# A change to a kernel

A Trainium2 kernel in raw Bass. Each change is traced through the code before it is run; then its result is given, and at the end why.

## The inputs

From the reference program:

~~~python
D_MODEL = 1024
BATCH = 1
SEQ = 512
DEPTH = 2
DEC_BATCH = 8
DEC_SEQ = 16
PAST_LEN = 1024
CHUNK = 64
N_MIXERS = 2
N_GLA_LAYERS = (DEPTH + 1) // 2
N_GDN_LAYERS = DEPTH // 2
DEEPNORM_ALPHA = (2.0 * DEPTH) ** 0.25
DEEPNORM_BETA = (8.0 * DEPTH) ** -0.25
LN_EPS = 1e-5
RMS_EPS = 1e-6
L2_EPS = 1e-6
FFN_RES = 0.5
GLA_HEADS = 4
GLA_DK = D_MODEL // 2 // GLA_HEADS
GLA_DV = D_MODEL // GLA_HEADS
GLA_GATE_RANK = 16
GLA_GATE_TAU = 16.0
GLA_QK_W = GLA_HEADS * GLA_DK
GLA_V_W = GLA_HEADS * GLA_DV
GLA_IN = 2 * GLA_QK_W + 2 * GLA_V_W
GDN_HEAD_DIM = 128
GDN_QK_HEADS = D_MODEL // GDN_HEAD_DIM
GDN_V_HEADS = 2 * GDN_QK_HEADS
GDN_KEY_W = GDN_QK_HEADS * GDN_HEAD_DIM
GDN_VAL_W = GDN_V_HEADS * GDN_HEAD_DIM
GDN_CONV = 4
GDN_CONV_DIM = 2 * GDN_KEY_W + GDN_VAL_W
GDN_IN = GDN_CONV_DIM + GDN_VAL_W + 2 * GDN_V_HEADS
D_FF = ((8 * D_MODEL // 3 + 127) // 128) * 128
kernel_name = 'hybrid_gla_gdn_macaron_stream_step'
~~~

The reference program's inputs, by name, type and shape:

~~~text
x_prompt: float32 [1, 512, 1024]
x_sample: float32 [8, 16, 1024]
state_gla: float32 [8, 1, 4, 128, 256]
state_gdn: float32 [8, 1, 16, 128, 128]
state_gdn_conv: float32 [8, 1, 3, 4096]
ln_g: float32 [2, 3, 1024]
ln_b: float32 [2, 3, 1024]
ffn1_w_gu: float32 [2, 1024, 5632]
ffn1_w_d: float32 [2, 2816, 1024]
ffn2_w_gu: float32 [2, 1024, 5632]
ffn2_w_d: float32 [2, 2816, 1024]
gla_w_in: float32 [1, 1024, 3072]
gla_w_a1: float32 [1, 1024, 16]
gla_w_a2: float32 [1, 16, 512]
gla_b_a: float32 [1, 512]
gla_norm_g: float32 [1, 256]
gla_w_o: float32 [1, 1024, 1024]
gdn_w_in: float32 [1, 1024, 6176]
gdn_conv_w: float32 [1, 4, 4096]
gdn_a_log: float32 [1, 16]
gdn_dt_bias: float32 [1, 16]
gdn_norm_g: float32 [1, 128]
gdn_w_o: float32 [1, 2048, 1024]
~~~

## The kernel

This version passes the check below. Parts that the changes do not touch are left out, as marked.

~~~python
from contextlib import ExitStack
import numpy as np
import concourse.bass as bass
from concourse import mybir
F32 = mybir.dt.float32
F32R = mybir.dt.float32r
U32 = mybir.dt.uint32
ALU = mybir.AluOpType
ACT = mybir.ActivationFunctionType
P = 128
D = 1024
KT = D // P
SEQ = 512
STREAMS, SLEN = 8, 16
TOK = SEQ + STREAMS * SLEN
TT = TOK // P
HALF = TOK // 2
PT = SEQ // P
# ... lines 19 to 24 left out
GLA_CHUNK = 64
NCK = SEQ // GLA_CHUNK
# ... lines 27 to 31 left out
HIST = CONV - 1
XPW = HIST + SEQ + STREAMS * (HIST + SLEN)
# ... lines 34 to 41 left out
CH_GLA = GLA_HEADS * 6 + KT
CH_GDN = 2 * (GDN_KH // 2 * 6 + KT)
N_CHUNKS = sum({"ffn": CH_FFN, "gla": CH_GLA, "gdn": CH_GDN}[kind] for kind, _ in PLAN)
C_ID, C_ONES, C_L128, C_L64, C_L16, C_NEG128, C_NEG16, C_BO16 = (P * i for i in range(8))
# ... lines 46 to 51 stand in the diff
    row, col = t[:, None], t[None, :]
    out = np.zeros((P, N_CONST), np.float32)
    out[:, C_ID:C_ID + P] = row == col
    out[:, C_ONES:C_ONES + P] = 1.0
    for at, n in ((C_L128, P), (C_L64, GLA_CHUNK), (C_L16, SLEN)):
        out[:, at:at + P] = (row <= col) & (row // n == col // n)
    out[:, C_NEG128:C_NEG128 + P] = np.where(out[:, C_L128:C_L128 + P] > 0, 0.0, NEG)
    out[:, C_NEG16:C_NEG16 + P] = np.where(out[:, C_L16:C_L16 + P] > 0, 0.0, NEG)
    out[:, C_BO16:C_BO16 + P] = row // SLEN == col // SLEN
    for lv in range(LEVELS):
        s = 2 ** lv
        lower = (row // (2 * s) == col // (2 * s)) & ((row // s) % 2 == 1) & ((col // s) % 2 == 0)
# ... lines 64 to 69 stand in the diff
    with ExitStack() as ctx:
        def sb(name, shape, dt=F32):
            return ctx.enter_context(nc.sbuf_tensor(name, shape, dt))
        x = sb("x", [P, KT, TOK])
# ... lines 74 to 80 left out
        cs = sb("cs", [P, N_CONST])
        lnc = sb("lnc", [P, DEPTH * 3, 2, KT])
        nrm = sb("nrm", [P, 4])
# ... lines 84 to 86 left out
        hist = sb("hist", [P, GDN_KH, 4 * STREAMS * HIST])
        newh = sb("newh", [P, GDN_KH, 4 * (STREAMS + 1) * HIST])
        work = sb("work", [P, 16384])
        gem = ctx.enter_context(nc.psum_tensor("gem", [P, 2, 2, 512], F32))
        msc = ctx.enter_context(nc.psum_tensor("msc", [P, 4, 512], F32))
        def view(at, *shape):
            n = int(np.prod(shape))
            v = work[:, at:at + n]
            if len(shape) == 1:
                return v
            names = "abcd"[:len(shape)]
            return v.rearrange(f"p ({' '.join(names)}) -> p {' '.join(names)}",
                               **{k: s for k, s in zip(names[1:], shape[1:])})
        def const(at, n=P):
            return cs[:, at:at + n]
        ident, ones = const(C_ID), const(C_ONES)
# ... lines 103 to 109 left out
            def at(self, step, j=0):
                return (number(step) * self.per + (j + 1 + self.before)) * self.by
# ... lines 112 to 134 left out
        def load_start(sp):
# ... lines 136 to 139 left out
            for dst, src in ((cs[:], consts), (lnc[:], ln_cols), (nrm[:], norm_cols)):
                sp.dma_start(dst, src).then_inc(inputs_loaded.sem, inputs_loaded.by)
        N_IN = 3
        def pe_tile(pe, T, par, kts, rh, rl, before=None):
# ... lines 144 to 269 left out
        def dve_down(dve, ph, b_down, scale, stats):
            def body(i):
                for par in range(2):
# ... lines 273 to 275 left out
                    dve.scalar_tensor_tensor(out=halves(xt), in0=halves(xt), scalar=scale, in1=slot(par),
                                             op0=ALU.mult, op1=ALU.add).then_inc(evacuated[par].sem, 1)
# ... lines 278 to 285 left out
                    else:
                        dve.wait_ge(sum_ready.sem, sum_ready.at(k - 1, 1))
                        dve.tensor_tensor(zsum, zsum, xt, ALU.add).then_inc(sum_ready.sem, sum_ready.by)
                        dve.wait_ge(sq_ready.sem, sq_ready.at(k))
                        dve.tensor_tensor(zsqs, zsqs, zsq, ALU.add).then_inc(sum_ready.sem, sum_ready.by)
# ... lines 291 to 331 left out
        def dve_ln(dve, ph):
# ... lines 333 to 342 left out
            dve.tensor_scalar(tmp5, tmp5, 0.0, eps, ALU.max, ALU.add).then_inc(stat_step.sem, stat_step.by)
# ... lines 344 to 385 left out
        pair = [flat[:, 0:TOK], flat[:, 2 * 512:2 * 512 + TOK]]
        def tiles5(ap):
            return ap.rearrange("p (t n) -> p t n", t=TT)
        def col(t, n=P):
            return slice(t * n, (t + 1) * n)
        def bc(ap, n):
            return ap.unsqueeze(2).broadcast_to([P, ap.shape[1], n])
# ... lines 393 to 396 left out
        def pe_tile_parts(pe, T, par, parts, need=None):
# ... lines 398 to 418 left out
        def pe_projection(pe, b_down, ready, last_step):
            def down(i):
                for par in range(2):
# ... lines 422 to 426 left out
                    pe_tile(pe, tile(b_down, 2, i, par), par, KT, hh, hl, before=need)
# ... lines 428 to 440 left out
        a_ket = view(12 * TOK, TT, P)
        a_att = view(13 * TOK, TT, P)
        a_vt = view(14 * TOK, TT, 2 * P)
        a_lah = view(16 * TOK, TT, P)
# ... lines 445 to 451 stand in the diff
        a_rank = view(10 * TOK, TOK)
        a_abs = view(8 * TOK, 2, 512)
        a_w1 = view(18 * TOK, KT, RANK)
        a_w2 = view(18 * TOK + 128, 512)
        a_b = view(18 * TOK + 640, 512)
        a_ss, a_std = small[:, 40:45], small[:, 48:53]
# ... lines 458 to 464 stand in the diff
        a_sst = Signal("gla_state_stored", per=2, by=16)
        GLA_ORDER = (4, 5, 0, 1, 2, 3)
        def gla_tile(i, j):
            return tile(base["gla", 0] + 4, 6, i, GLA_ORDER.index(j))
        def pe_gla(pe, occ):
# ... lines 470 to 482 left out
            for t in range(TT):
# ... lines 484 to 486 left out
                pe.matmul(bank, a_rank[0:RANK, col(t)], a_w2[0:RANK, :], start=True, stop=False)
# ... lines 488 to 491 left out
            def body(i, last=False):
                h = i
                def parts(a, b):
                    for n in range(a, b):
                        j = GLA_ORDER[n // KT]
                        if not (last and j < 4):
                            pe_tile_parts(pe, gla_tile(i, j), n // KT % 2, [n % KT])
# ... lines 499 to 520 left out
                for n in range(NCK):
# ... lines 522 to 528 left out
                    if n >= 2:
                        pe.wait_ge(gla["state"].sem, gla["state"].at(h, n - 2))
                    pe.matmul(msc[:, 2 + c, 0:2 * P], a_ket[rows, t, :], a_vt[rows, t, :],
                                     start=True, stop=True)\
                       .then_inc(gla["u_mm"].sem, gla["u_mm"].by)
                    if n == 0:
                        pe.wait_ge(gla["s_zero"].sem, gla["s_zero"].at(h))
                    else:
                        pe.wait_ge(gla["state"].sem, gla["state"].at(h, n - 1))
                    pe.matmul(msc[rows, t % 2, 0:2 * P], a_qd[:, n * GLA_CHUNK:(n + 1) * GLA_CHUNK], a_s,
                                     start=False, stop=True, skip_group_check=True)\
                       .then_inc(gla["o_mm"].sem, gla["o_mm"].by)
                    if n < 7:
                        parts(16 + 3 * n, 19 + 3 * n)
                pe.wait_ge(a_sld.sem, a_sld.at(h))
                pe.wait_ge(gla["state"].sem, gla["state"].at(h, NCK - 1))
                for d in range(2):
                    for s in range(STREAMS):
                        c0 = SEQ + s * SLEN
                        mm = pe.matmul(msc[:, 2, d * P + s * SLEN:d * P + (s + 1) * SLEN], a_sin[:, s, d, :],
                                       a_qd[:, c0:c0 + SLEN], start=True, stop=True)
                mm.then_inc(gla["qs_mm"].sem, gla["qs_mm"].by)
                parts(37, 40)
                pe.wait_ge(gla["o"].sem, gla["o"].at(h, PT - 2))
                pe.wait_ge(gla["qs"].sem, gla["qs"].at(h))
                pe.matmul(msc[:, 0, 0:2 * P], a_att[:, PT, :], a_vt[:, PT, :], start=True, stop=True,
                          skip_group_check=True)
                for d in range(2):
                    mm = pe.matmul(msc[:, 0, d * P:(d + 1) * P], a_f[:, d, :], ident, start=False, stop=True,
# ... lines 558 to 575 stand in the diff
                    for t in range(TT):
                        mm = pe.transpose(pair[d][:, col(t)], a_o[:, t, d * P:(d + 1) * P], ident)
                    mm.then_inc(gla["og_mm"].sem, gla["og_mm"].by)
            gla_loop(pe, body)
            pe_projection(pe, b + GLA_HEADS * 6, gla["split"], GLA_HEADS - 1)
        def v_tile(i, j):
            return tile(base["gla", 0], 6, i, j)
# ... lines 583 to 586 left out
        def act_gla(act, occ):
# ... lines 588 to 609 left out
            def body(i, last=False):
# ... lines 611 to 622 left out
                act.dma_start(a_sin.rearrange("p s d n -> p s (d n)"), gla_s[h]).then_inc(a_sld.sem, a_sld.by)
                act.wait_ge(gla["v_mm"].sem, gla["v_mm"].at(h, 0))
                act.copy(a_vt[:, :, 0:P], tiles5(pair[1])).then_inc(gla["v"].sem, gla["v"].by)
                act.wait_ge(gla["v_mm"].sem, gla["v_mm"].at(h, 1))
                act.copy(a_vt[:, :, P:2 * P], tiles5(pair[0])).then_inc(gla["v"].sem, gla["v"].by)
# ... lines 628 to 634 left out
                act.copy(a_ket, tiles5(pair[0])).then_inc(gla["ke"].sem, gla["ke"].by)
                tile_out(1)
                for n in range(NCK):
                    if n % 2:
                        act.wait_ge(gla["o_mm"].sem, gla["o_mm"].at(h, n))
# ... lines 640 to 642 left out
                act.wait_ge(gla["qs_mm"].sem, gla["qs_mm"].at(h))
                act.copy(a_f, msc[:, 2, 0:2 * P].rearrange("p (d n) -> p d n", d=2)).then_inc(gla["qs"].sem, gla["qs"].by)
                tile_out(4)
                act.wait_ge(gla["mid"].sem, gla["mid"].at(h))
                act.copy(a_o[:, PT, :], msc[:, 0, 0:2 * P]).then_inc(gla["o"].sem, gla["o"].by)
                for t in range(TT):
# ... lines 649 to 651 left out
                    ins = act.activation(a_sq, a_o[:, t, :], ACT.Square, accum_out=a_ss[:, t:t + 1])
                    ins.then_inc(gla["sq"].sem, 1)
# ... lines 654 to 656 left out
                act.wait_ge(gla["s_new"].sem, gla["s_new"].at(h, 1))
                act.dma_start(gla_s_out[h], a_sin.rearrange("p s d n -> p s (d n)")).then_inc(a_sst.sem, a_sst.by)
# ... lines 659 to 662 left out
        def dve_gla(dve, occ):
# ... lines 664 to 670 left out
            def body(i, last=False):
# ... lines 672 to 675 left out
                dve.tensor_copy(a_bs, pair[0]).then_inc(gla["bs"].sem, gla["bs"].by)
# ... lines 677 to 697 left out
                dve.memset(a_s, 0.0).then_inc(gla["s_zero"].sem, gla["s_zero"].by)
                dve.copy_predicated(a_att[:, 0:PT, :], over_tiles(const(C_L64), PT).bitcast(U32),
                                    tiles5(pair[1])[:, 0:PT, :])
                dve.copy_predicated(a_att[:, PT, :], const(C_L16).bitcast(U32), pair[1][:, SEQ:TOK])\
                   .then_inc(gla["att"].sem, gla["att"].by)
                for n in range(NCK):
                    dve.wait_ge(gla["u_mm"].sem, gla["u_mm"].at(h, n))
                    dve.wait_ge(gla["o_mm"].sem, gla["o_mm"].at(h, n))
                    end = (n + 1) * GLA_CHUNK - 1
                    if n == 0:
                        dve.wait_ge(gla["s_zero"].sem, gla["s_zero"].at(h))
                    else:
                        dve.wait_ge(gla["state"].sem, gla["state"].at(h, n - 1))
                    dve.scalar_tensor_tensor(out=a_s, in0=a_s, scalar=a_e[:, end:end + 1],
                                                    in1=msc[:, 2 + n % 2, 0:2 * P], op0=ALU.mult, op1=ALU.add)\
                       .then_inc(gla["state"].sem, gla["state"].by)
# ... lines 714 to 731 stand in the diff
                dve.wait_ge(gla["std"].sem, gla["std"].at(h))
                dve.reciprocal(a_std, a_std).then_inc(gla["rs"].sem, gla["rs"].by)
                dve.wait_ge(gla["rs"].sem, gla["rs"].at(h))
                dve.tensor_tensor(a_o, a_o, bc(a_std, 2 * P), ALU.mult).then_inc(gla["on"].sem, gla["on"].by)
                for d in range(2):
                    dve.wait_ge(gla["og_mm"].sem, gla["og_mm"].at(h, d))
                    dve.wait_ge(evacuated[d].sem, evacuated[d].at(half(gla_tile(i, 4 + d))))
                    if d:
                        dve.wait_ge(gla["split"].sem, gla["split"].at(h, 0))
                    dve.scalar_tensor_tensor(out=a_og, in0=pair[d], scalar=nrm[:, d:d + 1], in1=a_z[d],
                                                    op0=ALU.mult, op1=ALU.mult)\
                       .then_inc(gla["og"].sem, gla["og"].by)
# ... lines 744 to 747 left out
        def split_hidden(dve, src, slot_pair, d, step, S):
            to = slot_pair * 2 + d
            k = step * 2 + (d + (0 if S is gla else 2 * GLA_HEADS))
            dve.wait_ge(S["og"].sem, S["og"].at(step, d))
            dve.tensor_copy(hh[:, to, :], src).then_inc(split_hi.sem, 1)
            dve.wait_ge(split_hi.sem, k + 1)
            dve.tensor_tensor(hl[:, to, :], src, hh[:, to, :].bitcast(F32), ALU.subtract)\
               .then_inc(S["split"].sem, S["split"].by)
        NU = 2 * TT
        d_in = [view(j * TOK, TOK) for j in range(4)]
        d_xp, d_acc = view(4 * TOK, XPW), view(4 * TOK + XPW, XPW)
        AT = 4 * TOK + 2 * XPW
        d_qk = view(AT + TOK, TOK)
        d_qt = view(AT, TT, P)
        d_z = [view(AT, TOK), d_qk]
        AT += 2 * TOK
        d_kq = view(AT, 2, TOK)
        AT += 2 * TOK
        d_kt = view(AT, TT, P)
        AT += TOK
        d_vt = view(AT, 2, TT, P)
        AT += 2 * TOK
        d_at = view(AT, NU, P)
        AT += NU * P
        d_og = [view(AT - NU * P, TOK), view(AT - NU * P + TOK, TOK)]
        d_U = view(AT, NU, P)
        AT += NU * P
        d_dt = view(AT, NU, P)
        d_o = view(AT, TT, 2, P)
# ... lines 777 to 783 stand in the diff
        d_s = view(AT, 2, P)
        assert AT + 2 * P <= 16384
        d_sqs = small[:, 64:64 + P]
# ... lines 787 to 790 left out
        d_egs = gq[:, at2:at2 + STREAMS * GDN_VH].rearrange("p (s h) -> p s h", s=STREAMS)
        at2 += STREAMS * GDN_VH
        d_hq = gq[:, at2:at2 + NQ * TT * 2].rearrange("p (a t h) -> p a t h", a=NQ, t=TT)
        at2 += NQ * TT * 2
        d_hegs = gq[:, at2:at2 + STREAMS * 2].rearrange("p (s h) -> p s h", s=STREAMS)
        at2 += STREAMS * 2
        d_ss, d_rs = gq[:, at2:at2 + NU], gq[:, at2 + NU:at2 + 2 * NU]
        d_os, d_ors = gq[:, at2 + 2 * NU:at2 + 3 * NU], gq[:, at2 + 3 * NU:at2 + 4 * NU]
        at2 += 4 * NU
# ... lines 800 to 807 left out
            return d_hq[:, GN.index(name), t, v:v + 1]
        gdn = {n: Signal("gdn_" + n, per=p) for n, p in dict(
            ab_mm=1, gates=7, gact=5, cum_mm=1, cact=3, copied=1, zero=1, cum=1, neg=1, conv_h=1,
# ... lines 811 to 821 stand in the diff
        hist_stored = Signal("hist_stored", by=16)
        Z_PARTS = 4 * KT
        LEVEL_PARTS = {1: (18, 19), 2: (19, 24), 3: (24, 26), 4: (26, 26), 5: (26, 30), 6: (30, 32)}
        SEQ_PARTS = ((32, 33, 34, 35), (35, 35, 36, 37), (37, 37, 38, 39), (39, 39, 40, 40))
        CHAINS = ((slice(0, 4), 0, LEVELS), (slice(4, 8), 2, LEVELS), (slice(8, 10), 0, STREAM_LEVELS))
# ... lines 827 to 830 left out
        def unit(v, t):
            return 4 * v + t if t < PT else 8 + v
# ... lines 833 to 838 left out
        for lv, c, us, bank, n in chain_items():
# ... lines 840 to 845 left out
        def pe_gdn(pe, occ):
# ... lines 847 to 853 left out
            for t in range(TT):
                for k in range(KT):
                    mm = pe.matmul(msc[:, 0, t * 32:(t + 1) * 32], x[:, k, col(t)], d_wab[:, k, :],
# ... lines 857 to 860 left out
            for t in range(TT):
                pe.matmul(msc[:, 1, t * 16:(t + 1) * 16], const(C_L128 if t < PT else C_L16), d_gq[:, 0, t, :],
                          start=True, stop=True)
            for t in range(TT):
                pe.matmul(msc[:, 2, t * 16:(t + 1) * 16], ones if t < PT else const(C_BO16), d_gq[:, 0, t, :],
                          start=True, stop=True)
            for s in range(STREAMS):
                mm = pe.matmul(msc[:, 3, s * 16:(s + 1) * 16],
                               cs[:, C_M8 + s:C_M8 + s + 1].broadcast_to([P, P]), d_gq[:, 0, PT, :],
# ... lines 870 to 874 left out
            def body(hf, i, last=False):
                s = i + 4 * hf
                def parts(a, b):
                    for n in range(Z_PARTS if last else 0, 6 * KT):
# ... lines 879 to 885 stand in the diff
                pe.wait_ge(conv_act.sem, conv_act.at(s * 4 + 1))
                transposes(pe, pair[1], d_in[1], gdn["qk_mm"])
                parts(1, 8)
                for j, free in ((0, gdn["qt"]), (1, gdn["kt"])):
                    pe.wait_ge(conv_act.sem, conv_act.at(s * 4 + 2 + j))
                    pe.wait_ge(free.sem, free.at(s))
                    transposes(pe, pair[j], d_in[2 + j], gdn["v_mm"])
                parts(8, 9)
                pe.wait_ge(gdn["v"].sem, gdn["v"].at(s, 0))
                transposes(pe, pair[0], d_qt.rearrange("p t n -> p (t n)"), gdn["kq_mm"])
                pe.wait_ge(gdn["v"].sem, gdn["v"].at(s, 1))
                transposes(pe, pair[1], d_kt.rearrange("p t n -> p (t n)"), gdn["kq_mm"])
                parts(9, 11)
                pe.wait_ge(gdn["kq"].sem, gdn["kq"].at(s, 1))
                for out, j, signal in ((0, 0, gdn["kk_mm"]), (1, 1, gdn["qkm_mm"])):
                    for t in range(TT):
                        mm = pe.matmul(pair[out][:, col(t)], d_kq[:, 0, col(t)], d_kq[:, j, col(t)],
                                       start=True, stop=True)
                    mm.then_inc(signal.sem, signal.by)
                parts(11, 12)
                pe.wait_ge(gdn["hq"].sem, gdn["hq"].at(s))
                for v, free, j in ((0, gdn["kk"], 1), (1, gdn["qkm"], 0)):
                    pe.wait_ge(free.sem, free.at(s, j))
                    for t in range(TT):
                        tri, neg = (C_L128, C_NEG128) if t < PT else (C_L16, C_NEG16)
# ... lines 911 to 925 left out
                for lv in range(1, LEVELS):
                    def product_p(c):
# ... lines 928 to 932 left out
                        before = [(lv - 1, c)] + {0: [(lv - 1, 2)] if lv > 1 else [], 1: [], 2: [(lv, 0)]}[c]
                        pe.wait_ge(gdn["u"].sem, gdn["u"].at(s, max(ML[k] for k in before if k in ML)))
# ... lines 935 to 972 left out
                ks, qs, tw, o = (msc[:, j, 0:2 * P] for j in range(4))
                for t in range(PT):
                    if t == 0:
                        pe.wait_ge(gdn["s_zero"].sem, gdn["s_zero"].at(s))
                        pe.wait_ge(gdn["u"].sem, gdn["u"].at(s, ML[LEVELS - 1, 1]))
                    else:
                        pe.wait_ge(gdn["state"].sem, gdn["state"].at(s, t - 1))
# ... lines 980 to 1004 left out
                    parts(b, c)
                    pe.wait_ge(gdn["vn"].sem, gdn["vn"].at(s, t))
                    pe.wait_ge(gdn["att"].sem, gdn["att"].at(s, 1))
                    if t == PT - 1:
                        pe.wait_ge(gdn["w"].sem, gdn["w"].at(s, PT))
                    for v in range(2):
                        mm = pe.matmul(o[:, col(v)], d_at[:, unit(v, t), :], d_vn[:, v, :], start=True, stop=True)
                    mm.then_inc(gdn["o_mm"].sem, gdn["o_mm"].by)
                    pe.wait_ge(gdn["ke"].sem, gdn["ke"].at(s, t))
                    for v in range(2):
                        mm = pe.matmul(ks[:, col(v)], d_ke[:, v, :], d_vn[:, v, :], start=True, stop=True)
                    mm.then_inc(gdn["su_mm"].sem, gdn["su_mm"].by)
                    parts(c, d)
                pe.wait_ge(gdn["a"].sem, gdn["a"].at(s, PT))
                for v in range(2):
                    mm = pe.matmul(tw[:, col(v)], d_U[:, unit(v, PT), :], d_ws[:, v, :], start=True, stop=True)
                mm.then_inc(gdn["tw_mm"].sem, gdn["tw_mm"].by)
                parts(40, 41)
                pe.wait_ge(gdn["vn"].sem, gdn["vn"].at(s, PT))
                pe.wait_ge(gdn["o"].sem, gdn["o"].at(s, PT - 1))
                for v in range(2):
                    mm = pe.matmul(o[:, col(v)], d_at[:, unit(v, PT), :], d_vn[:, v, :], start=True, stop=True)
                mm.then_inc(gdn["o_mm"].sem, gdn["o_mm"].by)
# ... lines 1028 to 1053 stand in the diff
        def proj_start(hf):
            return base["gdn", 0] + (4 + 4 * 6 if hf == 0 else CH_GDN - KT)
        def gdn_loop(eng, hf, body):
            n = GDN_KH // 2 - hf
# ... lines 1058 to 1061 left out
        def act_gdn(act, occ):
            b = base["gdn", 0]
            def conv_in(T, par, tilenum, first):
# ... lines 1065 to 1069 left out
                act.copy(d_xp[:, XS0:XPW].rearrange("p (s n) -> p s n", s=STREAMS)[:, :, HIST:],
                                gem[:, par, 1, SEQ - HALF:HALF].rearrange("p (s n) -> p s n", s=STREAMS))\
# ... lines 1072 to 1104 left out
            def body(hf, i, last=False):
# ... lines 1106 to 1110 left out
                def tile_out(j):
# ... lines 1112 to 1118 left out
                    act.activation(halves(d_z[j - 4]), slot(j % 2), ACT.Silu).then_inc(evacuated[j % 2].sem, evacuated[j % 2].by)
                    act_split(act, T, j % 2)
                for j in range(2):
                    act.wait_ge(gdn["qk_mm"].sem, gdn["qk_mm"].at(s, j))
                    for t in range(TT):
# ... lines 1124 to 1126 left out
                        ins = act.activation(d_sqs, pair[j][:, col(t)], ACT.Square, accum_out=d_ss[:, k:k + 1])
                        ins.then_inc(gdn["sq"].sem, gdn["sq"].by)
# ... lines 1129 to 1131 left out
                for j in range(2):
                    act.wait_ge(gdn["v_mm"].sem, gdn["v_mm"].at(s, j))
                    act.copy(d_vt[:, j], tiles5(pair[j])).then_inc(gdn["v"].sem, gdn["v"].by)
                for j in range(2):
                    act.wait_ge(gdn["kq_mm"].sem, gdn["kq_mm"].at(s, j))
                    act.copy(d_kq[:, 1 - j, :], pair[j]).then_inc(gdn["kq"].sem, gdn["kq"].by)
                act.wait_ge(gdn["qkm_mm"].sem, gdn["qkm_mm"].at(s))
                act.copy(d_qk, pair[1]).then_inc(gdn["qkm"].sem, gdn["qkm"].by)
                for v in range(2):
                    act.wait_ge(gdn["dt_mm"].sem, gdn["dt_mm"].at(s, v))
                    for t in range(TT):
                        ins = act.activation(d_dt[:, unit(v, t), :], pair[v][:, col(t)], ACT.Exp,
                                             bias=num("ngc", t, v))
                    ins.then_inc(gdn["dt"].sem, gdn["dt"].by)
# ... lines 1146 to 1159 left out
                act.dma_start(d_sin, gdn_s[s]).then_inc(d_sld.sem, d_sld.by)
                tile_out(3)
                def squares(t):
                    for v in range(2):
                        k = 2 * t + v
                        act.wait_ge(gdn["o"].sem, gdn["o"].at(s, t))
                        if k:
                            act.wait_ge(gdn["osq"].sem, gdn["osq"].at(s, k - 1))
                        act.activation(d_sqs, d_o[:, t, v, :], ACT.Square, accum_out=d_os[:, k:k + 1])\
                           .then_inc(gdn["osq"].sem, gdn["osq"].by)
                def from_state(t):
                    act.wait_ge(gdn["ks_mm"].sem, gdn["ks_mm"].at(s, t))
                    for v in range(2):
                        src = msc[:, 1, col(v)] if t < PT else msc[:, 2, col(2 + v)]
                        ins = act.activation(d_o[:, t, v, :], src, ACT.Copy, scale=num("eg", t, v))
                    ins.then_inc(gdn["a"].sem, gdn["a"].by)
                def new_values(t):
                    act.wait_ge(gdn["tw_mm"].sem, gdn["tw_mm"].at(s, t))
                    for v in range(2):
                        ins = act.activation(d_vn[:, v, :], msc[:, 2, col(v)], ACT.Copy, scale=num("beta", t, v))
                    ins.then_inc(gdn["vn"].sem, gdn["vn"].by)
# ... lines 1181 to 1197 left out
                act.wait_ge(gdn["oss"].sem, gdn["oss"].at(s))
                act.activation(d_ors, d_os, ACT.Sqrt).then_inc(gdn["ostd"].sem, gdn["ostd"].by)
                tile_out(4)
                tile_out(5)
                act.wait_ge(gdn["s_new"].sem, gdn["s_new"].at(s, 1))
                act.dma_start(gdn_s_out[s], d_sin).then_inc(d_sst.sem, d_sst.by)
# ... lines 1204 to 1207 left out
        def dve_gdn(dve, occ):
            b = base["gdn", 0]
            def conv(T, par, tilenum, head, j, first=False, taps=range(CONV)):
# ... lines 1211 to 1218 left out
                for r in taps:
                    tap = convw[:, head, j * CONV + r:j * CONV + r + 1]
                    src = d_xp[:, r:r + XPW - HIST]
                    dst = d_acc[:, 0:XPW - HIST]
                    if r == 0:
                        ins = dve.tensor_scalar(dst, src, tap, None, ALU.mult)
                    else:
                        dve.wait_ge(conv_step.sem, conv_step.at(tilenum, r - 1))
                        ins = dve.scalar_tensor_tensor(out=dst, in0=src, scalar=tap, in1=dst, op0=ALU.mult,
                                                       op1=ALU.add)
                    ins.then_inc(conv_step.sem, conv_step.by)
# ... lines 1230 to 1233 left out
                dve.tensor_copy(new[:, 1:, :], seg[:, :, SLEN:SLEN + HIST]).then_inc(conv_done.sem, conv_done.by)
# ... lines 1235 to 1241 left out
            dve.tensor_tensor(d_y, ab[:, :, 0:GDN_VH], dtb, ALU.add).then_inc(gdn["gates"].sem, gdn["gates"].by)
            dve.tensor_copy(d_gq[:, 1], ab[:, :, GDN_VH:]).then_inc(gdn["gates"].sem, gdn["gates"].by)
            dve.wait_ge(gdn["gact"].sem, gdn["gact"].at(0, 2))
            dve.scalar_tensor_tensor(out=d_y, in0=d_y, scalar=0.0, in1=d_l, op0=ALU.max, op1=ALU.add)\
# ... lines 1246 to 1248 left out
            dve.tensor_tensor(d_y, d_y, d_adt[:, 0, :].unsqueeze(1).broadcast_to([P, TT, GDN_VH]), ALU.mult)\
# ... lines 1250 to 1253 left out
            dve.tensor_scalar(d_gq[:, 1], d_gq[:, 1], 1.0, None, ALU.add).then_inc(gdn["gates"].sem, gdn["gates"].by)
# ... lines 1255 to 1263 left out
            dve.wait_ge(gdn["cum"].sem, gdn["cum"].at(0))
            dve.tensor_tensor(d_gq[:, 3], d_glast, cum, ALU.subtract).then_inc(gdn["copied"].sem, gdn["copied"].by)
            dve.wait_ge(gdn["cact"].sem, gdn["cact"].at(0, 2))
# ... lines 1267 to 1273 stand in the diff
                s = i + 4 * hf
                def convolve(j, taps=range(CONV)):
                    if not last:
# ... lines 1277 to 1281 left out
                dve.wait_ge(gdn["sq"].sem, gdn["sq"].at(s, NU - 1))
                dve.tensor_scalar(d_ss, d_ss, L2_EPS, None, ALU.add).then_inc(gdn["ss"].sem, gdn["ss"].by)
# ... lines 1284 to 1289 left out
                dve.tensor_tensor(d_qt, tiles5(pair[0]), bc(d_rs[:, 0:TT], P), ALU.mult).then_inc(gdn["qt"].sem, gdn["qt"].by)
                dve.tensor_tensor(d_kt, tiles5(pair[1]), bc(d_rs[:, TT:NU], P), ALU.mult).then_inc(gdn["kt"].sem, gdn["kt"].by)
# ... lines 1292 to 1295 left out
                for v in range(2):
                    pu, su = slice(4 * v, 4 * v + 4), 8 + v
# ... lines 1298 to 1362 left out
                dve.memset(d_s, 0.0).then_inc(gdn["s_zero"].sem, gdn["s_zero"].by)
                def key_ends(t):
                    dve.wait_ge(gdn["kt"].sem, gdn["kt"].at(s))
                    if t:
                        dve.wait_ge(gdn["su_mm"].sem, gdn["su_mm"].at(s, t - 1))
                    for v in range(2):
                        ins = dve.tensor_scalar(d_ke[:, v, :], d_kt[:, t, :], num("ke", t, v), None, ALU.mult)
                    ins.then_inc(gdn["ke"].sem, gdn["ke"].by)
                def less_old(t):
                    dve.wait_ge(gdn["ks_mm"].sem, gdn["ks_mm"].at(s, t))
                    for v in range(2):
                        out, src = (d_w, msc[:, 0, col(v)]) if t < PT else (d_ws, msc[:, 3, col(v)])
                        ins = dve.scalar_tensor_tensor(out=out[:, v, :], in0=src, scalar=num("neg_eg", t, v),
                                                       in1=d_vt[:, v, t, :], op0=ALU.mult, op1=ALU.add)
                    ins.then_inc(gdn["w"].sem, gdn["w"].by)
                def outputs(t):
                    dve.wait_ge(gdn["o_mm"].sem, gdn["o_mm"].at(s, t))
                    dve.wait_ge(gdn["a"].sem, gdn["a"].at(s, t))
                    dve.tensor_tensor(d_o[:, t], d_o[:, t],
                                      msc[:, 3, 0:2 * P].rearrange("p (v n) -> p v n", v=2), ALU.add)\
                       .then_inc(gdn["o"].sem, gdn["o"].by)
                def decay_stream(v):
# ... lines 1385 to 1404 stand in the diff
                for t in range(PT):
                    key_ends(t)
                    less_old(t)
# ... lines 1408 to 1413 left out
                    if t == 3:
                        less_old(PT)
                    outputs(t)
                    dve.wait_ge(gdn["su_mm"].sem, gdn["su_mm"].at(s, t))
                    if t == 0:
                        dve.wait_ge(gdn["s_zero"].sem, gdn["s_zero"].at(s))
                    else:
                        dve.wait_ge(gdn["state"].sem, gdn["state"].at(s, t - 1))
                    for v in range(2):
                        ins = dve.scalar_tensor_tensor(out=d_s[:, v, :], in0=d_s[:, v, :],
                                                       scalar=num("egl", t, v), in1=msc[:, 0, col(v)],
                                                       op0=ALU.mult, op1=ALU.add)
                    ins.then_inc(gdn["state"].sem, gdn["state"].by)
# ... lines 1427 to 1433 stand in the diff
                dve.wait_ge(gdn["ostd"].sem, gdn["ostd"].at(s))
                dve.reciprocal(d_ors, d_ors).then_inc(gdn["ors"].sem, gdn["ors"].by)
                dve.wait_ge(gdn["ors"].sem, gdn["ors"].at(s))
# ... lines 1437 to 1445 stand in the diff
                dve_down(dve, ("gdn", 0), proj_start(hf), ALPHA if hf == 0 else 1.0, stats=hf == 1)
        PE_OF = {"ffn": pe_ffn, "gla": pe_gla, "gdn": pe_gdn}
        ACT_OF = {"ffn": act_ffn, "gla": act_gla, "gdn": act_gdn}
# ... lines 1449 to 1452 left out
        def _(sp):
            load_start(sp)
            for dst, src in ((a_w1, w_a1), (a_w2[0:RANK, :], w_a2), (a_b[0:1, :], b_a)):
                sp.dma_start(dst, src).then_inc(a_param.sem, a_param.by)
            for dst, src in ((d_wab, w_ab), (d_adt, a_dt.broadcast_to([P, 2, GDN_VH])),
                             (convw[:], conv_w), (hist[:], hist_in)):
                sp.dma_start(dst, src).then_inc(d_param.sem, d_param.by)
# ... lines 1460 to 1509 left out
    def put(w, row, col, rows=D):
# ... lines 1511 to 1550 left out
def kernel(**ins):
    import concourse.bacc as _bacc
    from concourse.bass_utils import run_bass_kernel_spmd as _run
    ins = {k: np.asarray(v) for k, v in ins.items()}
# ... lines 1555 to 1598 left out
~~~

## The check

Each version is built for the chip and then run in the instruction-level simulator with its race detector on. The run must end, and the outputs must be finite and agree with the reference within bounds. A version can fail by a data race, a semaphore race, a deadlock, NaN or inf, wrong values, a read of memory that it has not written, or a refusal by the build. The simulator fills memory that was never written with NaN and refuses most reads of bytes that still belong to an earlier tile.

## Change 1, to the kernel above

~~~diff
--- before.py
+++ after.py
@@ -46,6 +46,9 @@
 C_MASK = 8 * P
 C_M8 = C_MASK + LEVELS * P
 C_MEAN = C_M8 + STREAMS
+C_PAR = C_MEAN + 2
+ROWS = 32
+NROW = P // ROWS
 N_CONST = C_MEAN + 8
 def constants():
     t = np.arange(P)
@@ -64,6 +67,8 @@
         out[:, C_MASK + lv * P:C_MASK + (lv + 1) * P] = lower if lv else lower.T
     out[:, C_M8:C_M8 + STREAMS] = row // SLEN == np.arange(STREAMS)[None, :]
     out[:, C_MEAN] = 1.0 / D
+    for r in range(2):
+        out[:, C_PAR + r] = t // SLEN % 2 == r
     return out
 def build(nc, wstream, x_in, consts, ln_cols, w_a1, w_a2, b_a, norm_cols, w_ab, a_dt, conv_w, hist_in,
           gla_s, gdn_s, y_out, gla_p_out, gdn_p_out, hist_out, gla_s_out, gdn_s_out):
@@ -445,7 +450,7 @@
         a_o = view(16 * TOK, TT, 2 * P)
         a_sin = view(18 * TOK, STREAMS, 2, P)
         a_s = view(18 * TOK + 2048, 2 * P)
-        a_vx = view(8 * TOK, STREAMS, P)
+        a_vx = view(8 * TOK, 2, 2 * P)
         a_f = view(8 * TOK, 2, P)
         a_sq = view(8 * TOK + 1024, 2 * P)
         a_la = view(18 * TOK + 2304, TT, 512)
@@ -458,7 +463,7 @@
         gla = {n: Signal("gla_" + n, per=p) for n, p in dict(
             rank_mm=1, rank=1, logit_mm=TT, logit_act=3 * TT, la=TT, zeroed=1,
             lah=1, bc_mm=1, bs=1, v_mm=2, v=2, exp=2, kdiff=1, kexp=1, dec=3, ke_mm=1, ke=1, att_mm=1, att=1,
-            s_zero=1, u_mm=NCK, o_mm=NCK, state=NCK, o=TT, qs_mm=1, qs=1, vx=2, su_mm=2, s_dec=2, s_new=2,
+            s_zero=1, u_mm=NCK, o_mm=NCK, state=NCK, o=TT, qs_mm=1, qs=1, vx=1, su_mm=1, s_dec=1, s_new=2,
             sq=1, ss=1, std=1, rs=1, on=1, og_mm=2, og=2, split=2, mid=1).items()}
         a_param = Signal("gla_params_loaded", by=16)
         a_sld = Signal("gla_state_loaded", by=16)
@@ -558,18 +563,14 @@
                                    skip_group_check=True)
                 mm.then_inc(gla["mid"].sem, gla["mid"].by)
                 parts(40, 43)
-                for d in range(2):
-                    pe.wait_ge(gla["vx"].sem, gla["vx"].at(h, d))
-                    if d == 1:
-                        pe.wait_ge(gla["s_new"].sem, gla["s_new"].at(h, 0))
-                    for g in range(2):
-                        mm = pe.matmul(msc[:, 2 + g, :], a_ket[:, PT, :],
-                                       a_vx[:, 4 * g:4 * g + 4, :].rearrange("p s n -> p (s n)"),
-                                       start=True, stop=True)
-                    mm.then_inc(gla["su_mm"].sem, gla["su_mm"].by)
-                    if d == 0:
-                        parts(43, 46)
-                parts(46, 48)
+                pe.wait_ge(gla["o"].sem, gla["o"].at(h, PT))
+                pe.wait_ge(gla["vx"].sem, gla["vx"].at(h))
+                for j in range(NROW):
+                    two = slice(ROWS * j, ROWS * (j + 1))
+                    mm = pe.matmul(msc[:, j, :], a_ket[two, PT, :],
+                                   a_vx[two, :, :].rearrange("p r n -> p (r n)"), start=True, stop=True)
+                mm.then_inc(gla["su_mm"].sem, gla["su_mm"].by)
+                parts(43, 48)
                 pe.wait_ge(gla["on"].sem, gla["on"].at(h))
                 pe.wait_ge(gla["s_new"].sem, gla["s_new"].at(h, 1))
                 for d in range(2):
@@ -714,18 +715,18 @@
                 dve.wait_ge(gla["qs_mm"].sem, gla["qs_mm"].at(h))
                 dve.wait_ge(gla["mid"].sem, gla["mid"].at(h))
                 ends = a_e[:, SEQ:TOK].rearrange("p (s n) -> p s n", n=SLEN)[:, :, SLEN - 1:SLEN]\
-                    .broadcast_to([P, STREAMS, P])
-                for d in range(2):
-                    if d:
-                        dve.wait_ge(gla["su_mm"].sem, gla["su_mm"].at(h, 0))
-                    v = a_vt[:, PT, d * P:(d + 1) * P].unsqueeze(1).broadcast_to([P, STREAMS, P])
-                    m = bc(cs[:, C_M8:C_M8 + STREAMS], P)
-                    dve.tensor_tensor(a_vx, v, m, ALU.mult).then_inc(gla["vx"].sem, gla["vx"].by)
-                    dve.tensor_tensor(a_sin[:, :, d, :], a_sin[:, :, d, :], ends, ALU.mult).then_inc(gla["s_dec"].sem, gla["s_dec"].by)
-                    dve.wait_ge(gla["su_mm"].sem, gla["su_mm"].at(h, d))
-                    dve.wait_ge(gla["s_dec"].sem, gla["s_dec"].at(h, d))
-                    dve.tensor_tensor(a_sin[:, :, d, :], a_sin[:, :, d, :],
-                                             msc[:, 2:4, :].rearrange("p b (s n) -> p (b s) n", n=P), ALU.add)\
+                    .broadcast_to([P, STREAMS, 2 * P])
+                v = a_vt[:, PT, :]
+                for r in range(2):
+                    ins = dve.tensor_scalar(a_vx[:, r, :], v, cs[:, C_PAR + r:C_PAR + r + 1], None, ALU.mult)
+                ins.then_inc(gla["vx"].sem, gla["vx"].by)
+                every = a_sin.rearrange("p s d n -> p s (d n)")
+                dve.tensor_tensor(every, every, ends, ALU.mult).then_inc(gla["s_dec"].sem, gla["s_dec"].by)
+                dve.wait_ge(gla["su_mm"].sem, gla["su_mm"].at(h))
+                dve.wait_ge(gla["s_dec"].sem, gla["s_dec"].at(h))
+                for g in range(2):
+                    dve.tensor_tensor(every[:, 4 * g:4 * g + 4, :], every[:, 4 * g:4 * g + 4, :],
+                                      msc[:, 2 * g:2 * g + 2, :].rearrange("p b (r n) -> p (b r) n", r=2), ALU.add)\
                        .then_inc(gla["s_new"].sem, gla["s_new"].by)
                 dve.wait_ge(gla["sq"].sem, (h + 1) * TT)
                 dve.tensor_scalar(a_ss, a_ss, 1.0 / (2 * P), RMS_EPS, ALU.mult, ALU.add).then_inc(gla["ss"].sem, gla["ss"].by)
@@ -777,7 +778,7 @@
         AT += NU * P
         d_T, d_P, d_M = view(AT, NU, P), view(AT + NU * P, NU, P), view(AT + 2 * NU * P, NU, P)
         d_sin = view(AT, 2, STREAMS, P)
-        d_vx = view(AT + 2048, STREAMS, P)
+        d_vx = view(AT + 2048, 2, 2, P)
         d_f, d_ws = view(AT + 2048, 2, 2, P), view(AT + 2048 + 4 * P, 2, P)
         d_w, d_vn, d_ke = (view(AT + 3072 + j * 2 * P, 2, P) for j in range(3))
         AT += 3 * NU * P
@@ -811,11 +812,11 @@
             hq=1, qk_mm=2, sq=NU, ss=1, std=1, rs=2, qt=1, kt=1, v_mm=2, v=2, kq_mm=2, kq=2, kk_mm=1, kk=2, qkm_mm=1,
             qkm=1, dt_mm=2, dt=2, att=2, m=2, ml=3, tr_mm=3, p_mm=18, p=18, x_mm=15, y_mm=18, t0=3, t=15, u=21,
             s_zero=1, ks_mm=TT, f_mm=2, f=2, w=TT, a=TT, ke=TT, tw_mm=TT, vn=TT, o_mm=TT, o=TT, su_mm=PT, state=PT,
-            vx=2, ssu_mm=2, s_dec=2, s_new=2, osq=NU, oss=1, ostd=1, ors=1, on=1, og_mm=2, og=2, split=2).items()}
+            vx=1, ssu_mm=1, s_dec=2, s_new=2, osq=NU, oss=1, ostd=1, ors=1, on=1, og_mm=2, og=2, split=2).items()}
         d_param = Signal("gdn_params_loaded", by=16)
         d_sld = Signal("gdn_state_loaded", by=16)
         d_sst = Signal("gdn_state_stored", per=2, by=16, before=1)
-        gdn["s_new"].before = gdn["og"].before = 1
+        gdn["og"].before = 2
         conv_step = Signal("conv_step", per=4)
         conv_done = Signal("conv_done")
         conv_act = Signal("conv_silu_done")
@@ -879,7 +880,7 @@
                         if a <= n < b:
                             pe_tile_parts(pe, gdn_tile(hf, i, n // KT, last), n // KT % 2, [n % KT])
                 parts(0, 1)
-                pe.wait_ge(gdn["s_new"].sem, gdn["s_new"].at(s - 1, 1))
+                pe.wait_ge(gdn["og"].sem, gdn["og"].at(s - 1, 0))
                 pe.wait_ge(conv_act.sem, conv_act.at(s * 4))
                 transposes(pe, pair[0], d_in[0], gdn["qk_mm"])
                 pe.wait_ge(gdn["og"].sem, gdn["og"].at(s - 1, 1))
@@ -1028,26 +1029,21 @@
                 parts(41, 43)
                 pe.wait_ge(gdn["ke"].sem, gdn["ke"].at(s, PT))
                 pe.wait_ge(gdn["state"].sem, gdn["state"].at(s, PT - 1))
-                def stream_update(v):
-                    pe.wait_ge(gdn["vx"].sem, gdn["vx"].at(s, v))
-                    for g in range(2):
-                        mm = pe.matmul(msc[:, g, :], d_ke[:, v, :],
-                                       d_vx[:, 4 * g:4 * g + 4, :].rearrange("p s n -> p (s n)"),
-                                       start=True, stop=True)
-                    mm.then_inc(gdn["ssu_mm"].sem, gdn["ssu_mm"].by)
-                def turn_outputs(v):
+                pe.wait_ge(gdn["o"].sem, gdn["o"].at(s, PT))
+                pe.wait_ge(gdn["vx"].sem, gdn["vx"].at(s))
+                for v in range(2):
+                    for j in range(NROW):
+                        two = slice(ROWS * j, ROWS * (j + 1))
+                        mm = pe.matmul(msc[:, j, 2 * P * v:2 * P * (v + 1)], d_ke[two, v, :],
+                                       d_vx[two, v, :, :].rearrange("p r n -> p (r n)"), start=True, stop=True)
+                mm.then_inc(gdn["ssu_mm"].sem, gdn["ssu_mm"].by)
+                parts(43, 48)
+                pe.wait_ge(gdn["on"].sem, gdn["on"].at(s))
+                pe.wait_ge(gdn["s_new"].sem, gdn["s_new"].at(s, 1))
+                for v in range(2):
                     for t in range(TT):
-                        mm = pe.transpose(pair[1][:, col(t)], d_o[:, t, v, :], ident)
+                        mm = pe.transpose(pair[v][:, col(t)], d_o[:, t, v, :], ident)
                     mm.then_inc(gdn["og_mm"].sem, gdn["og_mm"].by)
-                stream_update(0)
-                parts(43, 46)
-                pe.wait_ge(gdn["on"].sem, gdn["on"].at(s))
-                turn_outputs(0)
-                parts(46, 48)
-                pe.wait_ge(gdn["s_new"].sem, gdn["s_new"].at(s, 0))
-                stream_update(1)
-                pe.wait_ge(gdn["og"].sem, gdn["og"].at(s, 0))
-                turn_outputs(1)
             for hf in range(2):
                 gdn_loop(pe, hf, body)
                 pe_projection(pe, proj_start(hf), gdn["split"], 4 * hf + 3)
@@ -1267,7 +1263,7 @@
             dve.tensor_scalar(d_gq[:, 5], d_gq[:, 2], -1.0, None, ALU.mult).then_inc(gdn["neg"].sem, gdn["neg"].by)
             dve.wait_ge(gdn["neg"].sem, gdn["neg"].at(0))
             conv(b + 3, 1, 3, 0, 3)
-            dve.memset(d_os, 0.0).then_inc(gdn["s_new"].sem, gdn["s_new"].by)
+            dve.memset(d_os, 0.0).then_inc(gdn["og"].sem, gdn["og"].by)
             dve.memset(d_ors, 0.0).then_inc(gdn["og"].sem, gdn["og"].by)
             dve.memset(d_rs, 0.0).then_inc(d_sst.sem, d_sst.by)
             def body(hf, i, last=False):
@@ -1385,20 +1381,21 @@
                     dve.wait_ge(gdn["f_mm"].sem, gdn["f_mm"].at(s, v))
                     dve.tensor_tensor(d_sin[:, v], d_sin[:, v], bc(d_hegs[:, :, v], P), ALU.mult)\
                        .then_inc(gdn["s_dec"].sem, gdn["s_dec"].by)
-                def spread_values(v):
-                    src = d_vn[:, v, :].unsqueeze(1).broadcast_to([P, STREAMS, P])
-                    dve.tensor_tensor(d_vx, src, bc(cs[:, C_M8:C_M8 + STREAMS], P), ALU.mult)\
-                       .then_inc(gdn["vx"].sem, gdn["vx"].by)
+                def spread_values():
+                    for r in range(2):
+                        ins = dve.tensor_scalar(d_vx[:, :, r, :], d_vn, cs[:, C_PAR + r:C_PAR + r + 1], None,
+                                                ALU.mult)
+                    ins.then_inc(gdn["vx"].sem, gdn["vx"].by)
                 def new_stream(v):
-                    dve.wait_ge(gdn["ssu_mm"].sem, gdn["ssu_mm"].at(s, v))
+                    dve.wait_ge(gdn["ssu_mm"].sem, gdn["ssu_mm"].at(s))
                     dve.wait_ge(gdn["s_dec"].sem, gdn["s_dec"].at(s, v))
-                    dve.tensor_tensor(d_sin[:, v], d_sin[:, v],
-                                      msc[:, 0:2, :].rearrange("p b (s n) -> p (b s) n", n=P), ALU.add)\
+                    pairs = d_sin[:, v].rearrange("p (j r) n -> p j (r n)", r=2)
+                    dve.tensor_tensor(pairs, pairs, msc[:, :, 2 * P * v:2 * P * (v + 1)], ALU.add)\
                        .then_inc(gdn["s_new"].sem, gdn["s_new"].by)
                 def gate_outputs(v):
                     dve.wait_ge(gdn["og_mm"].sem, gdn["og_mm"].at(s, v))
                     dve.wait_ge(evacuated[v].sem, evacuated[v].at(half(gdn_tile(hf, i, 4 + v, last))))
-                    dve.scalar_tensor_tensor(out=d_og[v], in0=pair[1], scalar=nrm[:, 2:3], in1=d_z[v],
+                    dve.scalar_tensor_tensor(out=d_og[v], in0=pair[v], scalar=nrm[:, 2:3], in1=d_z[v],
                                              op0=ALU.mult, op1=ALU.mult)\
                        .then_inc(gdn["og"].sem, gdn["og"].by)
                     split_hidden(dve, d_og[v], i, v, s, gdn)
@@ -1427,7 +1424,7 @@
                 key_ends(PT)
                 decay_stream(1)
                 dve.wait_ge(gdn["vn"].sem, gdn["vn"].at(s, PT))
-                spread_values(0)
+                spread_values()
                 outputs(PT)
                 dve.wait_ge(gdn["osq"].sem, gdn["osq"].at(s, NU - 1))
                 dve.tensor_scalar(d_os, d_os, 1.0 / P, RMS_EPS, ALU.mult, ALU.add).then_inc(gdn["oss"].sem, gdn["oss"].by)
@@ -1437,9 +1434,8 @@
                 flat_o = d_o.rearrange("p t v n -> p (t v) n")
                 dve.tensor_tensor(flat_o, flat_o, bc(d_ors, P), ALU.mult).then_inc(gdn["on"].sem, gdn["on"].by)
                 new_stream(0)
-                spread_values(1)
+                new_stream(1)
                 gate_outputs(0)
-                new_stream(1)
                 gate_outputs(1)
             for hf in range(2):
                 gdn_loop(dve, hf, body)
~~~

### Trace

**Step 1. Inventory.**
- Constants: `C_PAR = C_MEAN + 2`, `ROWS = 32`, `NROW = 4`, and two parity columns in `cs`.
- GLA buffer: `a_vx` shrinks from 1024 to 512 floats at `8 * TOK`.
- GLA signals: `vx`, `su_mm`, `s_dec` go from per=2 to per=1.
- GLA PE: four 32-row matmuls into `msc` banks 0 to 3, after new waits on `o` and `vx`.
- GLA DVE: two masked copies, one decay over all of `a_sin`, two adds.
- GDN buffer: `d_vx` becomes [P, 2, 2, P], 512 floats at `AT + 2048`.
- GDN signals: `vx`, `ssu_mm` become per=1; `s_new` loses `before`; `og.before = 2`.
- GDN PE start of body: waits on `og.at(s - 1, 0)` in place of `s_new`.
- GDN PE end: eight 32-row matmuls, then transposes into `pair[v]`.
- GDN DVE: a memset now increments `og`; `spread_values`, `new_stream`, `gate_outputs` and their order change.

**Step 2. Constants.** `N_CONST = C_MEAN + 8`, so columns C_MEAN+2 and +3 fit. `constants()` writes them before its return, and `load_start` copies all of `cs`. The value `t // SLEN % 2 == r` is 1 at r=0 for partitions 0-15, 32-47, and so on.

**Step 3. GLA arithmetic.** For j=0, `a_ket[0:32, PT, :]` contracts with `a_vx[0:32]`, flattened to 512 columns: r=0 keeps stream 0, r=1 keeps stream 1. Bank 0 is therefore [128, (r, 256)] for streams 0 and 1. For j=3, rows 96 to 127 give streams 6 and 7. DVE at g=1 reads banks 2 and 3 as "(b r) n": steps 512 and 256 merge to a uniform 256, giving [P, 4, 256] against `every[:, 4:8, :]`. The order (s, d n) matches `a_vt[:, PT, :]`, whose halves are d=0 and d=1.

**Step 4. Are the row slices legal and safe?** Both operands start at 0, 32, 64 or 96, and the Trainium skill's TensorE page lists those row positions. Its PSUM page warns that different row tiles must not write one bank together. Here row tile j writes only bank j. The output is 512 fp32, exactly one 2 KiB bank.

**Step 5. GLA bank reuse.** Which readers of banks 0 to 3 could still be running?
- Bank 0: `mid`, read by `act.copy(a_o[:, PT, :], msc[:, 0, 0:2 * P])`, which increments `o`. The new `o.at(h, PT)` is 5(h+1), the last of the head.
- Bank 1: the outputs of t=3, covered by the same wait.
- Bank 2: update n=6 and the `qs_mm` result, covered by `state` and `qs`.
- Bank 3: update n=7, read under `state.at(h, 7)`, which PE already awaited.

Does the added `o` wait close a cycle? ACT reaches that copy after `tile_out(4)` and `mid`. PE has issued `parts(37, 40)` and `mid` before waiting, so it holds neither back. The body of `tile_out` is left out; nothing printed makes it need `parts(43, 48)`.

**Step 6. GLA buffer order.** `a_vx` covers the first 512 floats, over `a_f` (256). DVE waits on `mid`, whose last matmul reads `a_f`. `a_sq` begins at +1024. The removed wait on `su_mm.at(h, 0)` guarded a second write of `a_vx`, which no longer exists. The decay of `a_sin` follows `qs_mm`, which read all d and s after `a_sld`. Then `s_dec.at(h)` = h+1 precedes the adds, so same-engine read-after-write is covered. The adds touch disjoint streams; `s_new` gets two increments per head, and ACT's store waits for `.at(h, 1)` = 2h+2. PE waits for that too before transposing into `pair`.

**Step 7. GDN signal offsets.** `at` is (number*per + j + 1 + before)*by. With before=2, at s=0, `og.at(-1, 0)` = -2+1+2 = 1 and `og.at(-1, 1)` = 2. DVE supplies both through the memsets of `d_os` and `d_ors`. At s=1 the values are 3 and 4, the two gates of head 0. At s=7, `og.at(6, 0)` = 15. `split_hidden` uses `og.at(s, d)` = 2s+3+d, matching its own gate. `s_new` has no initial increment now; with its default of no offset, `.at(s, 1)` is 2s+2, matching two adds per head. The definition of the default is left out, but the other signals start from zero with it. All `og` increments come from DVE, in order.

**Step 8. GDN start of body.** The removed wait on `s_new.at(s - 1, 1)` protected `pair[0]` when only updates used banks 0 and 1. The last reader of `pair[0]` is now `gate_outputs(0)`, signalled by `og.at(s - 1, 0)`; both adds precede it on DVE. `pair[1]` keeps `og.at(s - 1, 1)`.

**Step 9. GDN banks before the update.** Bank 0: `state.at(s, PT - 1)` and `w`. Bank 1: ACT's reads under `a.at(s, PT)`, awaited before the last `tw`. Bank 2: columns 256 up under `a`, 0 to 255 under `vn.at(s, PT)`. Bank 3: `w.at(s, PT)` and the added `o.at(s, PT)`. DVE calls `spread_values()` and then `outputs(PT)`, needing `vn`, `o_mm` and `a`, all reachable before PE stops. No cycle.

**Step 10. Second v pass into each bank.** Does start=True at v=1 spoil the v=0 columns? It clears bits, not data, and nothing accumulates later. The same row tile j returns to bank j, so no two row tiles share it.

**Step 11. GDN shapes and lifetimes.** `d_vx[:, :, r, :]` and `d_vn` are both [P, 2, P]. `pairs` is [P, 4, 256] and `msc[:, :, 2 * P * v:...]` is the same, with streams 2j+r in both. `d_vx` ends at AT+2560, exactly where `d_ws` starts. It covers `d_f`, whose PE reads precede `vn.at(s, PT)`. `d_ke` is rewritten next head only after DVE awaited `ssu_mm`.

**Step 12. GDN tail.** DVE issues `on`, add 0, add 1, gate 0, gate 1. PE does the update, `parts(43, 48)`, waits `on` and `s_new`, then transposes both halves. `pair[0]` is in banks 0-1 and `pair[1]` in 2-3 (offset 1024), so gate 0 can read while PE writes the other pair. The removed wait on `og.at(s, 0)` served a shared `pair[1]`. Gates need tiles 4 and 5 evacuated, which ACT does before its `s_new` wait.

**Step 13. Weighing.** No fault was found. The riskiest new access is the 32-row update over all four banks, closed by `pe.wait_ge(gdn["o"].sem, gdn["o"].at(s, PT))` together with the earlier `a`, `vn`, `w` and `state` waits. Residual risk lies in unseen users of the renumbered signals. The version is expected to pass.

Verdict before the run: it passes the check (chance of passing: 89 in 100).

### Result

The version passed the check. It also gave the right result on a Trainium2 chip.

## Why change 1 passed

A near version failed with a data race:

~~~text
PsumBankConflict: PSUM bank conflict (core 0): DVE READ(msc) and the earlier PE WRITE(msc) both use PSUM bank 4, partitions 0-31, and nothing orders them: the earlier instruction is PE instruction #12225 and engine DVE is only synchronized with PE instructions through #12224.
Prior Instruction I-10327 :  PE Matmult out=[dt.float32@msc_set+256:[[2048, 128], [1, 256]]] in=[dt.float32@work_set+14518:[[16384, 32], [1, 256]], dt.float32@work_set+15926:[[16384, 32], [1, 128]]] start_tensor_calc=True stop_tensor_calc=True tile_size=(32, 128) tile_position=(0, 0) 
[cut]
~~~

From that version to this one:

~~~diff
--- before.py
+++ after.py
@@ -813,5 +813,5 @@
             qkm=1, dt_mm=2, dt=2, att=2, m=2, ml=3, tr_mm=3, p_mm=18, p=18, x_mm=15, y_mm=18, t0=3, t=15, u=21,
             s_zero=1, ks_mm=TT, f_mm=2, f=2, w=TT, a=TT, ke=TT, tw_mm=TT, vn=TT, o_mm=TT, o=TT, su_mm=PT, state=PT,
-            vx=1, ssu_mm=2, s_dec=2, s_new=2, osq=NU, oss=1, ostd=1, ors=1, on=1, og_mm=2, og=2, split=2).items()}
+            vx=1, ssu_mm=1, s_dec=2, s_new=2, osq=NU, oss=1, ostd=1, ors=1, on=1, og_mm=2, og=2, split=2).items()}
         d_param = Signal("gdn_params_loaded", by=16)
         d_sld = Signal("gdn_state_loaded", by=16)
@@ -1037,5 +1037,5 @@
                         mm = pe.matmul(msc[:, j, 2 * P * v:2 * P * (v + 1)], d_ke[two, v, :],
                                        d_vx[two, v, :, :].rearrange("p r n -> p (r n)"), start=True, stop=True)
-                    mm.then_inc(gdn["ssu_mm"].sem, gdn["ssu_mm"].by)
+                mm.then_inc(gdn["ssu_mm"].sem, gdn["ssu_mm"].by)
                 parts(43, 48)
                 pe.wait_ge(gdn["on"].sem, gdn["on"].at(s))
@@ -1388,5 +1388,5 @@
                     ins.then_inc(gdn["vx"].sem, gdn["vx"].by)
                 def new_stream(v):
-                    dve.wait_ge(gdn["ssu_mm"].sem, gdn["ssu_mm"].at(s, v))
+                    dve.wait_ge(gdn["ssu_mm"].sem, gdn["ssu_mm"].at(s))
                     dve.wait_ge(gdn["s_dec"].sem, gdn["s_dec"].at(s, v))
                     pairs = d_sin[:, v].rearrange("p (j r) n -> p j (r n)", r=2)
~~~

The tightest place is the GDN stream update. Its eight matmuls write columns `2 * P * v:2 * P * (v + 1)` of every `msc` bank, so both values of `v` share all four banks. `new_stream(0)` then reads `msc[:, :, 0:256]`, again all four. Disjoint columns do not help: the Trainium skill's PSUM page says two engines conflict by bank and 32-partition quadrant, whatever the addresses.

What keeps it right is that `mm.then_inc(gdn["ssu_mm"].sem, gdn["ssu_mm"].by)` stands after both loops, and DVE waits on `gdn["ssu_mm"].at(s)` before either add. Matmuls complete in program order, so one increment on the last covers all eight.

The near version incremented once per `v` and waited on `.at(s, v)`. Its message names a PE write at `msc_set+256` with `tile_position=(0, 0)`: the `v=1`, `j=0` matmul, #12225. DVE was ordered only through #12224, likely the last `v=0` matmul, and the read is likely `new_stream(0)`, whose own line is cut. `gem` fills four banks, so PSUM bank 4 is `msc` bank 0. That build on a chip: not run.

Before the update, the waits on `state`, `a`, `vn`, `w` and `gdn["o"].at(s, PT)` retire the earlier readers.

The trace in hindsight. The forecast was right. Step 9 decided much of it by listing the readers that must finish before the update. Step 10 came nearest to the near version's fault: it asked whether `v=1` spoils the `v=0` columns, but not whether DVE may read them while PE writes the same bank. No step quotes the placement of the `ssu_mm` increment as the closing line, and step 13 names only waits ahead of the update. Step 5 rested on the left-out body of `tile_out`, step 7 on the left-out Signal default, step 11 on unprinted `d_f` reads, and step 12 on the unprinted definition of `flat`. The clean run settles the doubt about a cycle and about unseen users of the renumbered signals.

To carry over. When a change lets matmuls of two passes write different columns of the same PSUM banks, check that the reader of the first pass waits for the last matmul of the second, or that PE waits for that reader before the second pass, because the conflict goes by bank and quadrant, not by column.
